# A change to a kernel

A Trainium2 kernel in Tile for eight cores. Each change is traced through the code before it is run; then its result is given, and at the end why.

## The inputs

From the reference program:

~~~python
D_MODEL = 1024
BATCH = 1
SEQ = 512
DEPTH = 1
HEAD_DIM = 64
MOBA_HEADS = 8
MOBA_BLOCK = 256
MOBA_TOPK = 3
SWA_Q_HEADS = 8
SWA_KV_HEADS = 2
SWA_WINDOW = 128
N_REL_BUCKETS = 32
REL_MAX_DISTANCE = 2048
D_FF = 4 * D_MODEL
Q_CHUNK = 128
NORM_EPS = 1e-6
MOBA_WIDTH = MOBA_HEADS * HEAD_DIM
SWA_Q_WIDTH = SWA_Q_HEADS * HEAD_DIM
SWA_KV_WIDTH = SWA_KV_HEADS * HEAD_DIM
N_ATTN_HEADS = MOBA_HEADS + SWA_Q_HEADS
IN_WIDTH = 3 * MOBA_WIDTH + SWA_Q_WIDTH + 2 * SWA_KV_WIDTH + 2 * D_MODEL
kernel_name = "hybrid_moba_swa_gated_block"
_drawn_inputs = setup_float32
def setup_float32(seed: int = 0) -> dict:
    key = jax.random.key(0)
    ks = jax.random.split(key, 20)
    f32 = jnp.float32
    nrm = lambda k, shape, s: jax.random.normal(k, shape, f32) * s
    return {
        "x": nrm(ks[0], (BATCH, SEQ, D_MODEL), 1.0),
        "rel_bias": nrm(ks[1], (N_REL_BUCKETS, N_ATTN_HEADS), 0.5),
        "g_mix": 1.0 + nrm(ks[2], (DEPTH, D_MODEL), 0.02),
        "w_in": nrm(ks[3], (DEPTH, D_MODEL, IN_WIDTH), D_MODEL ** -0.5),
        "b_gate": nrm(ks[4], (DEPTH, 2 * D_MODEL), 0.02),
        "q_norm_a": 1.0 + nrm(ks[5], (DEPTH, HEAD_DIM), 0.02),
        "k_norm_a": 1.0 + nrm(ks[6], (DEPTH, HEAD_DIM), 0.02),
        "q_norm_b": 1.0 + nrm(ks[7], (DEPTH, HEAD_DIM), 0.02),
        "k_norm_b": 1.0 + nrm(ks[8], (DEPTH, HEAD_DIM), 0.02),
        "sinks": nrm(ks[9], (DEPTH, SWA_Q_HEADS), 0.5),
        "w_branch_a": nrm(ks[10], (DEPTH, MOBA_WIDTH, D_MODEL), MOBA_WIDTH ** -0.5),
        "w_branch_b": nrm(ks[11], (DEPTH, SWA_Q_WIDTH, D_MODEL), SWA_Q_WIDTH ** -0.5),
        "w_out": nrm(ks[12], (DEPTH, D_MODEL, D_MODEL), D_MODEL ** -0.5),
        "g_ffn": 1.0 + nrm(ks[13], (DEPTH, D_MODEL), 0.02),
        "w_ff1": nrm(ks[14], (DEPTH, D_MODEL, D_FF), D_MODEL ** -0.5),
        "w_ff2": nrm(ks[15], (DEPTH, D_FF, D_MODEL), D_FF ** -0.5),
    }
def setup_float32(seed=0):
    import zlib
    import numpy as np
    out = dict(_drawn_inputs(seed))
    spreads = {}
    factors = {'g_mix': 8.0,
     'b_gate': 8.0,
     'q_norm_a': 8.0,
     'k_norm_a': 8.0,
     'q_norm_b': 8.0,
     'k_norm_b': 8.0,
     'sinks': 29.841,
     'g_ffn': 8.669}
    for name, (base, spread) in spreads.items():
        noise = np.random.default_rng([zlib.crc32(name.encode()), seed]).standard_normal(out[name].shape)
        drawn = base * np.exp(spread * noise) if base else spread * noise
        out[name] = __import__('jax').numpy.asarray(drawn.astype(out[name].dtype))
    for name, factor in factors.items():
        out[name] = (out[name] * factor).astype(out[name].dtype)
    return out
def setup_inputs():
    return {k: jnp.asarray(v).astype(jnp.bfloat16) for k, v in setup_float32(0).items()}
~~~

## The kernel

This version passes the check below. Parts that the changes do not touch are left out, as marked.

~~~python
import numpy as np
import ml_dtypes
from concourse import mybir, bass
from concourse.libnrt import PhysicalAddress, get_dma_mask_from_physical, logical_to_physical_core_id
BF = mybir.dt.bfloat16
F16 = mybir.dt.float16
F32 = mybir.dt.float32
ACTF = mybir.ActivationFunctionType
ALU = mybir.AluOpType
NEG = -1e30
EPS = 1e-6
def input_shard_spec():
    return {
        "w_branch_a": (None, None, "hbm"),
        "w_branch_b": (None, None, "hbm"),
        "w_out": (None, "hbm", None),
        "w_ff1": (None, None, ("core_b", "hbm")),
        "w_ff2": (None, ("core_b", "hbm"), None),
    }
def peers(arm):
    lg = arm.logical
    base = lg - lg % 8
    return lg % 8, [PhysicalAddress.from_phys(logical_to_physical_core_id((base + r) % 128, arm.node_id_4, trn_type="TRN2")) for r in range(8)]
def split_masks(me, dsts, per):
    taken = 0
    order = sorted(range(len(dsts)), key=lambda i: bin(get_dma_mask_from_physical(me, dsts[i])).count("1"))
    masks = [0] * len(dsts)
    for i in order:
        free = get_dma_mask_from_physical(me, dsts[i]) & ~taken
        es = [e for e in range(16) if free >> e & 1][:per]
        assert len(es) == per
        m = sum(1 << e for e in es)
        taken |= m
        masks[i] = m
    return masks
def bucket(d):
    n = np.maximum(d, 0)
    nf = np.maximum(n, 1).astype(np.float32)
    large = 16 + (np.log(nf / np.float32(16)) / np.float32(np.log(2048 / 16)) * np.float32(16)).astype(np.int32)
    large = np.minimum(large, 31)
    return np.where(n < 16, n, large)
def host_consts():
    oh = np.zeros((33, 1024), np.float32)
    for n in range(640):
        d = 511 - n
        if d >= 0:
            oh[bucket(np.array(d)), n] = 1
        else:
            oh[32, n] = NEG
    for n in range(384):
        d = 255 - n
        if 0 <= d < 128:
# ... lines 53 to 64 stand in the diff
    nc = tc.nc
    out = outs[0]
    oh_np, c_np = host_consts()
    oh_d = nc.inline_tensor(oh_np, name="onehot_c")
    c_d = nc.inline_tensor(c_np, name="ident_c")
    w_in = ins["w_in"]
    x = ins["x"]
    POOL = [mybir.EngineType.Pool]
    def after(a, b):
        tc.add_manual_dep(a.ins, b.ins.name, mybir.DependencyInfo(mybir.DependencyClass.Sync, mybir.DependencyReason.DATA), reason="load order")
    with tc.sbuf_pool(name="sb", bufs=1) as sb, tc.sbuf_pool(name="rot", bufs=3) as rot, \
            tc.psum_pool(name="pt", bufs=2) as p_t, tc.psum_pool(name="pq", bufs=2) as p_q, \
            tc.psum_pool(name="pl", bufs=3) as p_l, tc.psum_pool(name="pv", bufs=1) as p_v, \
            tc.manual_schedule():
        pools = {"t": p_t, "q": p_q, "l": p_l, "v": p_v}
        def ps(tag, dt=F32, shape=(128, 512)):
# ... lines 81 to 87 stand in the diff
        RB = sbt([128, 3, 1024], BF, "RB")
        OG = sbt([128, 4, 1024], BF, "OG")
        eps = sbt([128, 1], F32, "eps")
        tbl = sbt([33, 2], BF, "tbl")
        warm = sbt([128, 512], BF, "warm")
# ... lines 93 to 99 stand in the diff
        wqkv = sbt([128, 8, 3, 128], BF, "wqkv")
        wg = sbt([128, 8, 256], BF, "wg")
        x_own = sbt([128, 1024], BF, "x_own")
        wA = sbt([128, 4, 512], BF, "wA")
        wB = sbt([128, 4, 512], BF, "wB")
        wo = sbt([128, 4, 1024], BF, "wo")
        w1 = sbt([128, 8, 1024], BF, "w1")
        w2 = sbt([128, 8, 1024], BF, "w2")
        id16 = sbt([128, 128], F16, "id16")
        ones = sbt([128, 1], BF, "ones")
        u = sbt([1, 1024], BF, "u")
        idb = cst[:, 0, :]
        J = cst[:, 1, :]
# ... lines 113 to 143 stand in the diff
                nc.tensor.matmul(hp[:], lhsT=warm[:, 0:128], rhs=warm[:], start=True, stop=True)
        heat(5)
# ... lines 146 to 205 stand in the diff
            def sq(h):
                sqs[h] = rot.tile([128, 512], BF, name="sq")
# ... lines 208 to 217 stand in the diff
                nc.vector.scalar_tensor_tensor(kh[:, c], qk[h][:, 256:512], kn, lgs[h][:, 256:512], ALU.mult, ALU.mult)
                nc.vector.scalar_tensor_tensor(qh[:, c], qk[h][:, 0:256], qn[:], lgs[h][:, 0:256], ALU.mult, ALU.mult)
            gps = [None, None]
# ... lines 221 to 231 stand in the diff
                t = T()
                t.i, t.br, t.lo = i, br, 64 * br
                t.k0 = 0 if br == 0 else max(0, i - 1) * 128
                t.n = (i + 1) * 128 - t.k0
                t.ext = t.n + br
                return t
            def Lmm(t):
                t.L = ps("l")
                bias = TA[:, (3 - t.i) * 128:512] if t.br == 0 else TB[:, 256 - t.n:257]
                nc.tensor.matmul(t.L[:, 0:t.ext], lhsT=J, rhs=bias, start=True, stop=False, skip_group_check=True)
                nc.tensor.matmul(t.L[:, 0:t.n], lhsT=qh[t.lo:t.lo + 64, t.i * 128:(t.i + 1) * 128], rhs=kh[t.lo:t.lo + 64, t.k0:t.k0 + t.n], start=False, stop=True, skip_group_check=True)
            def mx(t):
                t.nm = rot.tile([128, 1], F32, name="nm", bufs=4)
                nc.vector.reduce_max(t.nm[:], t.L[:, 0:t.ext], axis=mybir.AxisListType.X, negate=True)
            def ex(t):
                t.P = rot.tile([128, 512], F16, name="P", bufs=4)
                t.l = rot.tile([128, 1], F32, name="l", bufs=4)
                nc.scalar.activation(t.P[:, 0:t.ext], t.L[:, 0:t.ext], ACTF.Exp, bias=t.nm[:], accum_out=t.l[:])
            def dgn(t):
# ... lines 251 to 257 stand in the diff
                    nc.tensor.matmul(t.pt[:, kb * 128:(kb + 1) * 128], lhsT=t.P[:, kb * 128:(kb + 1) * 128], rhs=t.dg[:], start=True, stop=True)
            def pte(t):
                t.PT = rot.tile([128, 512], F16, name="PT")
                if t.br == 0:
                    nc.vector.tensor_copy(t.PT[:, 0:t.n], t.pt[:, 0:t.n])
                else:
                    nc.scalar.copy(t.PT[:, 0:t.n], t.pt[:, 0:t.n])
            yps = [None, None]
            def pvm(t):
                h = t.i // 2
                if yps[h] is None:
                    yps[h] = ps("v")
                c = (t.i % 2) * 256 + t.br * 128
                nb = t.n // 128
                for kb in range(nb):
                    nc.tensor.matmul(yps[h][0:64, c:c + 128], lhsT=V[:, t.k0 // 128 + kb, t.lo:t.lo + 64], rhs=t.PT[:, kb * 128:(kb + 1) * 128], start=(kb == 0), stop=(kb == nb - 1), skip_group_check=True)
            def yev(i):
                h = i // 2
                c = (i % 2) * 256
                return nc.scalar.copy(yT[:, i, :, :].rearrange("p a b -> p (a b)"), yps[h][0:64, c:c + 256])
# ... lines 278 to 299 stand in the diff
            for t in range(2):
                nc.sync.dma_start(out=wo[:, :, t * 512:(t + 1) * 512], in_=ins["w_out"][0, :, t * 512:(t + 1) * 512].rearrange("(t p) c -> p t c", p=128))
            nc.sync.dma_start(out=x_own[:], in_=x[0, bass.ds((pid // 2) * 128, 128), :])
# ... lines 303 to 362 stand in the diff
                if n - 3 >= 1 and n - 3 < 8:
                    ptm(ts[n - 3])
# ... lines 365 to 400 stand in the diff
            Ap = ps("q")
            Bp = ps("q")
            ta = sbt([128, 4, 128], BF, "ta")
            tb = sbt([128, 4, 128], BF, "tb")
            for g in range(2):
                sl = slice(2 * g, 2 * g + 2)
                for (W, P_, bi, tt) in ((wA, Ap, 0, ta), (wB, Bp, 1, tb)):
# ... lines 408 to 414 stand in the diff
            for kk in range(2):
                for j in range(8):
                    for k in (2 * kk, 2 * kk + 1):
                        nc.tensor.matmul(x1p[j // 4][:, (j % 4) * 128:(j % 4 + 1) * 128], lhsT=wo[:, k, j * 128:(j + 1) * 128], rhs=mT[:, k, :], start=(k == 0 and j % 4 == 0), stop=True, skip_group_check=True)
            for g in range(2):
                if g == 0:
                    nc.scalar.copy(XS[:, 0:4, :].rearrange("p a b -> p (a b)"), x1p[g][:])
                else:
                    nc.vector.tensor_copy(XS[:, 4:8, :].rearrange("p a b -> p (a b)"), x1p[g][:])
                sl = slice(4 * g, 4 * g + 4)
                for arm in tc.SwitchCoreId(POOL, n=512):
                    r, p_ = peers(arm)
                    me = p_[r].phys
                    q = p_[r ^ 1]
                    tcc.remote_dma_fused([bass.RemoteDMATransfer(dma_engine_mask=get_dma_mask_from_physical(me, q.phys), src=bass.Src(XS[:, sl, :]),
                        dst=bass.Dst(XR[:, sl, :], rid=q.rid, pnc=q.pnc, write_sem=S[2 + 10 * g].sem))])
                    tcc.wait_inc(S[2 + 10 * g], bin(get_dma_mask_from_physical(q.phys, me)).count("1"), acquire=[XR[:, sl, :]])
            heat(3)
            for j in range(8):
                nc.tensor.matmul(x1p[j // 4][:, (j % 4) * 128:(j % 4 + 1) * 128], lhsT=x_own[:, j * 128:(j + 1) * 128], rhs=idb, start=False, stop=True, skip_group_check=True)
            x1b = sbt([128, 8, 128], BF, "x1b")
            sq2 = sbt([128, 8, 128], BF, "sq2")
            for g in range(2):
                sl = slice(g * 4, g * 4 + 4)
                nc.vector.tensor_tensor(x1b[:, sl, :], x1p[g][:].rearrange("p (a b) -> p a b", a=4), XR[:, sl, :], ALU.add)
                for k in range(g * 4, g * 4 + 4):
                    if g == 0:
                        nc.scalar.activation(H2[:, 0, k, :], x1b[:, k, :], ACTF.Copy, scale=vt[:, k:k + 1])
                    else:
                        lh = nc.vector.tensor_scalar(H2[:, 0, k, :], x1b[:, k, :], vt[:, k:k + 1], None, ALU.mult)
            for arm in tc.SwitchCoreId(POOL, n=512):
                r, p_ = peers(arm)
                me = p_[r].phys
                q = p_[r ^ 2]
                tcc.remote_dma_fused([bass.RemoteDMATransfer(dma_engine_mask=get_dma_mask_from_physical(me, q.phys), src=bass.Src(H2[:, 0]),
                    dst=bass.Dst(H2[:, 1], rid=q.rid, pnc=q.pnc, write_sem=S[3].sem))])
                tcc.wait_inc(S[3], bin(get_dma_mask_from_physical(q.phys, me)).count("1"), acquire=[H2[:, 1]])
            for f in range(4):
                d = nc.sync.dma_start(out=w2[:, :, f * 256:(f + 1) * 256], in_=ins["w_ff2"][0, :, f * 256:(f + 1) * 256].rearrange("(t p) c -> p t c", p=128))
                after(d, lh)
            nc.gpsimd.tensor_tensor(sq2[:], x1b[:], x1b[:], ALU.mult)
            gT = sbt([128, 8, 2, 128], BF, "gT")
            r2 = sbt([128, 1], F32, "r2")
            x1r = sbt([128, 1024], BF, "x1r")
            for sl in range(2):
                for f in range(2):
                    zp = ps("t")
                    for k in range(8):
                        for ft in range(4):
                            c0 = f * 512 + ft * 128
                            nc.tensor.matmul(zp[:, ft * 128:(ft + 1) * 128], lhsT=w1[:, k, c0:c0 + 128], rhs=H2[:, sl, k, :], start=(k == 0 and ft == 0), stop=True, skip_group_check=True)
                    zr = rot.tile([128, 4, 128], BF, name="zr")
                    nc.scalar.activation(zr[:].rearrange("p a b -> p (a b)"), zp[:], ACTF.Relu)
                    nc.vector.tensor_tensor(gT[:, f * 4:f * 4 + 4, sl, :], zr[:], zr[:], ALU.mult)
                    if f == 0 and sl == 1:
                        sp = ps("v")
                        for k in range(8):
                            nc.tensor.matmul(sp[:, 0:1], lhsT=sq2[:, k, :], rhs=ones[:], start=(k == 0), stop=(k == 7))
                        nc.vector.tensor_scalar(r2[:], sp[:, 0:1], EPS, None, ALU.add)
                        nc.vector.reciprocal(r2[:], r2[:])
                        xrp = ps("v", BF, (128, 8, 128))
                        for k in range(8):
                            nc.tensor.transpose(xrp[:, k, :], x1b[:, k, :], idb)
                        nc.scalar.copy(x1r[:], xrp[:].rearrange("p a b -> p (a b)"))
            SB = sbt([128, 2, 1024], BF, "SB")
            base = sbt([128, 1024], F32, "base")
            sm = sbt([128, 1024], BF, "sm")
            FIN = sbt([128, 1024], BF, "FIN")
            def ffn2(c):
                cs = slice(c * 256, c * 256 + 256)
                for sl in (1, 0):
                    pp = ps("q" if sl else "l")
                    for f in range(8):
                        nc.tensor.matmul(pp[:, 0:256], lhsT=gT[:, f, sl, :], rhs=w2[:, f, cs], start=(f == 0), stop=(f == 7))
                    nc.scalar.copy(SB[:, sl, cs], pp[:, 0:256])
                nc.vector.scalar_tensor_tensor(base[:, cs], pp[:, 0:256], r2[:], x1r[:, cs], ALU.mult, ALU.add)
                for arm in tc.SwitchCoreId(POOL, n=512):
                    r, p_ = peers(arm)
                    me = p_[r].phys
                    ts = []
                    qs = [r ^ 1, r ^ 2, r ^ 3]
                    ms = split_masks(me, [p_[q].phys for q in qs], 5)
                    for j, q in enumerate(qs):
                        o = (q % 2) * 64
                        ts.append(bass.RemoteDMATransfer(dma_engine_mask=ms[j], src=bass.Src(SB[o:o + 64, 0 if j == 0 else 1, cs]),
                            dst=bass.Dst(RB[o:o + 64, j, cs], rid=p_[q].rid, pnc=p_[q].pnc, write_sem=S[4 + c].sem)))
                    tcc.remote_dma_fused(ts)
                tcc.wait_inc(S[4 + c], 15, acquire=[RB[:, :, cs]])
            def fin(c):
                cs = slice(c * 256, c * 256 + 256)
                nc.vector.tensor_tensor(sm[:, cs], RB[:, 0, cs], RB[:, 1, cs], ALU.add)
                nc.vector.tensor_tensor(sm[:, cs], sm[:, cs], RB[:, 2, cs], ALU.add)
                nc.vector.scalar_tensor_tensor(FIN[:, cs], sm[:, cs], r2[:], base[:, cs], ALU.mult, ALU.add)
                for arm in tc.SwitchCoreId(POOL, n=512):
                    r, p_ = peers(arm)
                    me = p_[r].phys
                    o = (r % 2) * 64
                    tcc.remote_dma_fused([bass.RemoteDMATransfer(dma_engine_mask=get_dma_mask_from_physical(me, p_[0].phys), src=bass.Src(FIN[o:o + 64, cs]),
                        dst=bass.Dst(OG[o:o + 64, r // 2, cs], rid=p_[0].rid, pnc=p_[0].pnc, write_sem=S[8 + c].sem))])
                    if r == 0:
                        tot = sum(bin(get_dma_mask_from_physical(p_[s].phys, p_[0].phys)).count("1") for s in range(8))
                        tcc.wait_inc(S[8 + c], tot, acquire=[OG[:, :, cs]])
                nc.sync.dma_start(out=out[0, :, cs].rearrange("(q p) c -> p q c", p=128), in_=OG[:, :, cs], cond=(pid == 0))
# ... lines 518 to 525 left out
~~~

## The check

Each version is built for the chip and then run in the instruction-level simulator with its race detector on. The run must end, and the outputs must be finite and agree with the reference within bounds. A version can fail by a data race, a semaphore race, a deadlock, NaN or inf, wrong values, a read of memory that it has not written, or a refusal by the build. The simulator fills memory that was never written with NaN and refuses most reads of bytes that still belong to an earlier tile. Tile gives a tile its slot at its first write; tiles of one tag take their slots in the order in which the code first writes them, while other ready work may be reordered; a deadlock over slots is found when the kernel is built.

## Change 1, to the kernel above

~~~diff
--- before.py
+++ after.py
@@ -53,12 +53,17 @@
             oh[bucket(np.array(d)), 640 + n] = 1
         else:
             oh[32, 640 + n] = NEG
-    c = np.zeros((128, 3, 128), np.float32)
+    c = np.zeros((128, 4, 128), np.float32)
+    c[:, 3] = np.eye(128) * (EPS / 1024)
     c[:, 0] = np.eye(128)
     c[:, 1] = np.eye(128)[::-1]
     c[:64, 2, :64] = 1 / 64
     c[64:, 2, 64:] = 1 / 64
-    return oh.astype(ml_dtypes.bfloat16), c.reshape(128, 384).astype(ml_dtypes.bfloat16)
+    return oh.astype(ml_dtypes.bfloat16), c.reshape(128, 512).astype(ml_dtypes.bfloat16)
+def ydma(me, a, b):
+    n = min(bin(get_dma_mask_from_physical(me, d)).count("1") for d in (a, b))
+    both = bin(get_dma_mask_from_physical(me, a) | get_dma_mask_from_physical(me, b)).count("1")
+    return min(n, both // 2)
 def p2p(arm_pa, dst_pa):
     return get_dma_mask_from_physical(arm_pa, dst_pa)
 def kernel(tc, ins, outs):
@@ -81,7 +86,7 @@
             return pools[tag].tile(list(shape), dt, tag=tag, name="ps_" + tag)
         def sbt(shape, dt, nm):
             return sb.tile(list(shape), dt, name=nm)
-        GT = sbt([128, 2, 4, 128], BF, "GT")
+        GT = sbt([128, 2, 4, 128], F16, "GT")
         Y = sbt([128, 4, 2, 128], BF, "Y")
         XR = sbt([128, 8, 128], BF, "XR")
         H2 = sbt([128, 2, 8, 128], BF, "H2")
@@ -93,7 +98,7 @@
         TB = sbt([128, 257], BF, "TB")
         TA = sbt([128, 512], BF, "TA")
         xt = [sbt([128, 1024], BF, f"xt{i}") for i in range(4)]
-        cst = sbt([128, 3, 128], BF, "cst")
+        cst = sbt([128, 4, 128], BF, "cst")
         oh = sbt([33, 1024], BF, "oh")
         vec = sbt([12, 128], BF, "vec")
         vgm = sbt([8, 128], BF, "vgm")
@@ -113,31 +118,40 @@
         bo = cst[:, 2, :]
         nc.vector.memset(warm[:], 0.0)
         nc.vector.memset(eps[:], EPS)
+        eps2 = sbt([128, 1], F32, "eps2")
+        nc.vector.memset(eps2[:], EPS * EPS)
+        lnh = sbt([128, 1], F32, "lnh")
+        nc.vector.memset(lnh[:], float(np.log(0.5)))
         nc.vector.memset(tbl[:], 1.0)
         nc.vector.memset(ones[:], 1.0 / 1024)
-        nc.vector.memset(RB[:], 0.0)
-        nc.scalar.dma_start(out=cst[:], in_=c_d[:, :].rearrange("p (a b) -> p a b", a=3))
-        for i in range(4):
+        nc.scalar.dma_start(out=cst[:], in_=c_d[:, :].rearrange("p (a b) -> p a b", a=4))
+        nc.scalar.dma_start(out=vgm[:], in_=ins["g_mix"][0, :].rearrange("(t p) -> t p", p=128))
+        nc.scalar.preload_act_table_set("natural_log_exp_and_others")
+        def ldx(i):
             nc.sync.dma_start(out=xt[i][:], in_=x[0, i * 128:(i + 1) * 128, :])
-        nc.scalar.dma_start(out=vgm[:], in_=ins["g_mix"][0, :].rearrange("(t p) -> t p", p=128))
-        nc.scalar.dma_start(out=oh[:], in_=oh_d[:, :])
-        nc.scalar.preload_act_table_set("natural_log_exp_and_others")
+        ldx(0)
+        ldx(1)
+        pid = nc.sync.partition_id()
+        nc.gpsimd.dma_start(out=oh[:], in_=oh_d[:, :])
         pp = nc.gpsimd.partition_id()
         nc.gpsimd.dma_start(out=tbl[0:32, :], in_=ins["rel_bias"][:, :].rearrange("b (c h) -> b c h", c=2)[:, :, bass.ds(pp, 1)].rearrange("b c h -> b (c h)"))
         nc.gpsimd.dma_start(out=vec[10:11, 0:64], in_=ins["q_norm_a"][:, :])
         nc.gpsimd.dma_start(out=vec[10:11, 64:128], in_=ins["q_norm_b"][:, :])
         nc.gpsimd.dma_start(out=vec[11:12, 0:64], in_=ins["k_norm_a"][:, :])
         nc.gpsimd.dma_start(out=vec[11:12, 64:128], in_=ins["k_norm_b"][:, :])
-        nc.gpsimd.dma_start(out=TB[:, 256:257], in_=ins["sinks"][:, bass.ds(pp, 1)].to_broadcast([128, 1]))
         nc.gpsimd.dma_start(out=vec[8:10, :], in_=ins["b_gate"][0, bass.ds(pp * 256, 256)].rearrange("(b p) -> b p", p=128))
         nc.gpsimd.dma_start(out=vec[0:8, :], in_=ins["g_ffn"][0, :].rearrange("(t p) -> t p", p=128))
-        pid = nc.sync.partition_id()
+        nc.gpsimd.dma_start(out=TB[:, 256:257], in_=ins["sinks"][:, bass.ds(pp, 1)].to_broadcast([128, 1]))
         def wcols(off, n):
             return w_in[0, :, bass.ds(off, n)].rearrange("(t p) c -> p t c", p=128)
         nc.sync.dma_start(out=wqkv[:, :, 1, 0:64], in_=wcols(512 + pid * 64, 64))
         nc.sync.dma_start(out=wqkv[:, :, 1, 64:128], in_=wcols(2048 + (pid // 4) * 64, 64))
         nc.sync.dma_start(out=wqkv[:, :, 0, 0:64], in_=wcols(pid * 64, 64))
         nc.sync.dma_start(out=wqkv[:, :, 0, 64:128], in_=wcols(1536 + pid * 64, 64))
+        ldx(2)
+        ldx(3)
+        nc.sync.dma_start(out=wqkv[:, :, 2, 0:64], in_=wcols(1024 + pid * 64, 64))
+        nc.sync.dma_start(out=wqkv[:, :, 2, 64:128], in_=wcols(2176 + (pid // 4) * 64, 64))
         def heat(n):
             hp = ps("v")
             for i in range(n):
@@ -146,60 +160,59 @@
         nc.vector.tensor_copy(id16[:], idb)
         with tc.collective(replica_groups=[list(range(8))], shared_outs=[GT[:], Y[:], XR[:], H2[:, 1], RB[:], OG[:]], sems=13) as tcc:
             S = tcc.sems
-            hT = sbt([128, 8, 512], F16, "hT")
+            hT = sbt([128, 8, 512], BF, "hT")
+            wq = sbt([128, 8, 3, 128], F16, "wq")
+            wgs = sbt([128, 8, 256], F16, "wgs")
             qh = sbt([128, 512], F16, "qh")
             kh = sbt([128, 512], F16, "kh")
             V = sbt([128, 4, 128], BF, "V")
-            gsb = sbt([128, 4, 2, 128], BF, "gsb")
+            gsb = sbt([128, 4, 2, 128], F16, "gsb")
             yT = sbt([64, 4, 2, 128], BF, "yT")
             gm = sbt([128, 8], F32, "gm")
             vt = sbt([128, 12], F32, "vt")
             hbg = sbt([128, 2], F32, "hbg")
             qn = sbt([128, 1], F32, "qn")
             kn = vt[:, 11:12]
-            rr = [sbt([128, 1], F32, f"rr{i}") for i in range(4)]
-            ss = [sbt([128, 1], F32, f"ss{i}") for i in range(4)]
-            hs = [sbt([128, 1024], F16, f"hs{i}") for i in range(4)]
+            ss = sbt([128, 4], F32, "ss")
+            ssB = sbt([128, 4, 128], BF, "ssB")
+            onesw = sbt([128, 128], F16, "onesw")
+            lr = sbt([128, 4], F32, "lr")
+            rr = sbt([128, 4], F32, "rr")
+            rh = sbt([128, 4], F32, "rh")
+            rB = sbt([128, 4, 128], F16, "rB")
+            R = sbt([128, 512], F32, "R")
+            nc.vector.memset(onesw[:], 1.0)
             def stat(i, eng):
                 junk = rot.tile([128, 1024], BF, name="junk")
                 if eng == "a":
-                    nc.scalar.activation(junk[:], xt[i][:], ACTF.Square, accum_out=ss[i][:])
+                    nc.scalar.activation(junk[:], xt[i][:], ACTF.Square, accum_out=ss[:, i:i + 1])
                 else:
-                    nc.vector.scalar_tensor_tensor(junk[:], xt[i][:], 1.0, xt[i][:], ALU.mult, ALU.mult, accum_out=ss[i][:])
-            def rs(i):
-                nc.scalar.activation(rr[i][:], ss[i][:], ACTF.Ln, bias=eps[:], scale=1.0 / 1024)
-                nc.scalar.activation(rr[i][:], rr[i][:], ACTF.Exp, scale=-0.5)
-            def scl(i, eng):
-                if eng == "v":
-                    nc.vector.tensor_scalar(hs[i][:], xt[i][:], rr[i][:], None, ALU.mult)
-                else:
-                    nc.gpsimd.tensor_scalar(hs[i][:], xt[i][:], rr[i][:], 1.0, ALU.mult, ALU.mult)
+                    nc.vector.scalar_tensor_tensor(junk[:], xt[i][:], 1.0, xt[i][:], ALU.mult, ALU.mult, accum_out=ss[:, i:i + 1])
+            def spread(i):
+                nc.gpsimd.tensor_scalar(ssB[:, i, :], onesw[:], ss[:, i:i + 1], 1.0, ALU.mult, ALU.mult)
             tps = [None] * 4
             def trans(i):
-                tps[i] = ps("t", F16, (128, 8, 128))
+                tps[i] = ps("t", BF, (128, 8, 128))
                 for k in range(8):
-                    nc.tensor.transpose(tps[i][:, k, :], hs[i][:, k * 128:(k + 1) * 128], id16[:])
+                    nc.tensor.transpose(tps[i][:, k, :], xt[i][:, k * 128:(k + 1) * 128], idb)
             def evac(i, k0, k1, eng):
                 c = slice(i * 128, (i + 1) * 128)
-                if eng == "v":
-                    nc.vector.tensor_tensor(hT[:, k0:k1, c], tps[i][:, k0:k1, :], gm[:, k0:k1].unsqueeze(2).to_broadcast([128, k1 - k0, 128]), ALU.mult)
-                else:
-                    for k in range(k0, k1):
-                        nc.scalar.activation(hT[:, k, c], tps[i][:, k, :], ACTF.Copy, scale=gm[:, k:k + 1])
+                (nc.vector.tensor_copy if eng == "v" else nc.scalar.copy)(hT[:, k0:k1, c], tps[i][:, k0:k1, :])
             qk = [None, None]
-            def proj(h, s):
-                if qk[h] is None:
-                    qk[h] = ps("q")
+            def proj(h):
+                qk[h] = ps("q")
                 for k in range(8):
-                    nc.tensor.matmul(qk[h][:, s * 256:(s + 1) * 256], lhsT=wqkv[:, k, s, :], rhs=hT[:, k, h * 256:h * 256 + 256], start=(k == 0), stop=(k == 7), skip_group_check=True)
+                    for s in (1, 0):
+                        nc.tensor.matmul(qk[h][:, s * 256:(s + 1) * 256], lhsT=wq[:, k, s, :], rhs=hT[:, k, h * 256:h * 256 + 256], start=(k == 0 and s == 1), stop=True, skip_group_check=True)
             def vproj(h):
                 vp = ps("v")
                 for i in range(2):
                     for k in range(8):
-                        nc.tensor.matmul(vp[:, i * 128:(i + 1) * 128], lhsT=hT[:, k, (2 * h + i) * 128:(2 * h + i + 1) * 128], rhs=wqkv[:, k, 2, :], start=(k == 0), stop=(k == 7))
+                        nc.tensor.matmul(vp[:, i * 128:(i + 1) * 128], lhsT=hT[:, k, (2 * h + i) * 128:(2 * h + i + 1) * 128], rhs=wq[:, k, 2, :], start=(k == 0), stop=(k == 7))
                 return vp
             def vevac(h, vp):
-                nc.scalar.copy(V[:, 2 * h:2 * h + 2, :].rearrange("p a b -> p (a b)"), vp[:, 0:256])
+                for i in range(2):
+                    nc.scalar.activation(V[:, 2 * h + i, :], vp[:, i * 128:(i + 1) * 128], ACTF.Copy, scale=rh[:, 2 * h + i:2 * h + i + 1])
             sqs = [None, None]
             s2s = [None, None]
             lgs = [None, None]
@@ -208,10 +221,14 @@
                 nc.scalar.activation(sqs[h][:], qk[h][:], ACTF.Square)
             def s2(h):
                 s2s[h] = ps("l")
-                nc.tensor.matmul(s2s[h][:], lhsT=bo, rhs=sqs[h][:], start=True, stop=True)
+                nc.tensor.matmul(s2s[h][:], lhsT=bo, rhs=sqs[h][:], start=True, stop=False, skip_group_check=True)
+                for s in range(2):
+                    for i in range(2):
+                        c = s * 256 + i * 128
+                        nc.tensor.matmul(s2s[h][:, c:c + 128], lhsT=ssB[:, 2 * h + i, :], rhs=cst[:, 3, :], start=False, stop=True, skip_group_check=True)
             def lnexp(h):
                 lgs[h] = rot.tile([128, 512], F32, name="lg")
-                nc.scalar.activation(lgs[h][:], s2s[h][:], ACTF.Ln, bias=eps[:])
+                nc.scalar.activation(lgs[h][:], s2s[h][:], ACTF.Ln, bias=eps2[:])
                 return nc.scalar.activation(lgs[h][:], lgs[h][:], ACTF.Exp, scale=-0.5)
             def qkn(h):
                 c = slice(h * 256, h * 256 + 256)
@@ -221,11 +238,13 @@
             def gmm(b):
                 gps[b] = ps("q")
                 for k in range(8):
-                    nc.tensor.matmul(gps[b][:], lhsT=wg[:, k, b * 128:(b + 1) * 128], rhs=hT[:, k, :], start=(k == 0), stop=(k == 7))
+                    nc.tensor.matmul(gps[b][:], lhsT=wgs[:, k, b * 128:(b + 1) * 128], rhs=hT[:, k, :], start=(k == 0), stop=(k == 7))
+            gzs = [None, None]
+            def gmul(b):
+                gzs[b] = rot.tile([128, 512], F32, name="gz")
+                nc.vector.tensor_tensor(gzs[b][:], gps[b][:], R[:], ALU.mult)
             def gact(b):
-                ge = rot.tile([128, 512], F32, name="ge")
-                nc.scalar.activation(ge[:], gps[b][:], ACTF.Tanh, bias=hbg[:, b:b + 1], scale=0.5)
-                nc.gpsimd.tensor_scalar(gsb[:, :, b, :], ge[:].rearrange("p (a b) -> p a b", a=4), 0.5, 0.5, ALU.mult, ALU.add)
+                nc.scalar.activation(gsb[:, :, b, :], gzs[b][:].rearrange("p (a b) -> p a b", a=4), ACTF.Tanh, bias=hbg[:, b:b + 1], scale=0.5)
             class T:
                 pass
             def tile_(i, br):
@@ -251,7 +270,10 @@
                 t.rl = rot.tile([128, 1], F32, name="rl", bufs=4)
                 nc.vector.reciprocal(t.rl[:], t.l[:])
                 t.dg = rot.tile([128, 128], F16, name="dg", bufs=4)
-                nc.gpsimd.tensor_scalar(t.dg[:], id16[:], t.rl[:], 1.0, ALU.mult, ALU.mult)
+                if t.i < 2:
+                    nc.gpsimd.tensor_scalar(t.dg[:], id16[:], t.rl[:], 1.0, ALU.mult, ALU.mult)
+                else:
+                    nc.vector.tensor_scalar(t.dg[:], id16[:], t.rl[:], None, ALU.mult)
             def ptm(t):
                 t.pt = ps("t")
                 for kb in range(t.n // 128):
@@ -278,22 +300,24 @@
             gp0 = ps("v")
             nc.tensor.matmul(gp0[:, 0:8], lhsT=vgm[:], rhs=cst[0:8, 0, 0:8], start=True, stop=True)
             nc.vector.tensor_copy(gm[:], gp0[:, 0:8])
+            trans(0)
+            heat(2)
             stat(0, "a")
-            rs(0)
+            evac(0, 0, 8, "v")
+            trans(1)
             u0 = ps("q")
             nc.tensor.matmul(u0[0:1, :], lhsT=tbl[:, 0:1], rhs=oh[:, 0:512], start=True, stop=True)
             u1 = ps("q")
             nc.tensor.matmul(u1[0:1, 0:128], lhsT=tbl[:, 0:1], rhs=oh[:, 512:640], start=True, stop=True)
             nc.tensor.matmul(u1[0:1, 128:512], lhsT=tbl[:, 1:2], rhs=oh[:, 640:1024], start=True, stop=True)
-            stat(1, "v")
-            scl(0, "v")
-            nc.vector.tensor_copy(u[:, 0:512], u0[0:1, :])
+            heat(4)
+            stat(1, "a")
+            evac(1, 0, 8, "v")
+            nc.scalar.copy(u[:, 0:512], u0[0:1, :])
             nc.scalar.copy(u[:, 512:1024], u1[0:1, :])
             ua = u[:, :]
             nc.sync.dma_start(out=TA[:], in_=bass.AP(ua.tensor, ua.offset, [list(ua.ap[0]), [1, 128], [1, 512]]))
             nc.sync.dma_start(out=TB[:, 0:256], in_=bass.AP(ua.tensor, ua.offset + 640, [list(ua.ap[0]), [1, 128], [1, 256]]))
-            nc.sync.dma_start(out=wqkv[:, :, 2, 0:64], in_=wcols(1024 + pid * 64, 64))
-            nc.sync.dma_start(out=wqkv[:, :, 2, 64:128], in_=wcols(2176 + (pid // 4) * 64, 64))
             nc.sync.dma_start(out=wg[:], in_=wcols(2304 + pid * 256, 256))
             nc.sync.dma_start(out=wA[:], in_=ins["w_branch_a"][0].rearrange("(t p) c -> p t c", p=128))
             nc.sync.dma_start(out=wB[:], in_=ins["w_branch_b"][0].rearrange("(t p) c -> p t c", p=128))
@@ -303,60 +327,77 @@
             def ld1(f, hh):
                 return nc.sync.dma_start(out=w1[:, hh * 4:hh * 4 + 4, f * 512:(f + 1) * 512], in_=ins["w_ff1"][0, hh * 512:(hh + 1) * 512, f * 512:(f + 1) * 512].rearrange("(t p) c -> p t c", p=128))
             ld1(0, 0)
-            rs(1)
-            heat(2)
-            trans(0)
-            scl(1, "v")
+            spread(0)
+            spread(1)
+            for k in range(8):
+                nc.vector.tensor_scalar(wq[:, k, 0:2, :], wqkv[:, k, 0:2, :], gm[:, k:k + 1], None, ALU.mult)
+            proj(0)
             stat(2, "a")
-            evac(0, 0, 8, "v")
-            trans(1)
-            rs(2)
-            stat(3, "a")
-            scl(2, "p")
-            evac(1, 0, 6, "v")
-            evac(1, 6, 8, "a")
-            rs(3)
-            scl(3, "v")
+            sq(0)
             trans(2)
-            vps = ps("v")
-            nc.tensor.matmul(vps[:, 0:12], lhsT=vec[:], rhs=cst[0:12, 0, 0:12], start=True, stop=True)
-            proj(0, 1)
             evac(2, 0, 8, "v")
+            s2(0)
             trans(3)
             evac(3, 0, 4, "v")
             evac(3, 4, 8, "a")
+            lnexp(0)
+            vps = ps("v")
+            nc.tensor.matmul(vps[:, 0:12], lhsT=vec[:], rhs=cst[0:12, 0, 0:12], start=True, stop=True)
             nc.vector.tensor_copy(vt[:], vps[:, 0:12])
             nc.vector.tensor_scalar(qn[:], vt[:, 10:11], 0.125, None, ALU.mult)
             nc.vector.tensor_scalar(hbg[:], vt[:, 8:10], 0.5, None, ALU.mult)
-            proj(0, 0)
-            sq(0)
-            proj(1, 1)
-            s2(0)
-            lnexp(0)
-            proj(1, 0)
+            stat(3, "v")
+            spread(2)
+            spread(3)
+            for k in range(8):
+                nc.gpsimd.tensor_scalar(wq[:, k, 2, :], wqkv[:, k, 2, :], gm[:, k:k + 1], 1.0, ALU.mult, ALU.mult)
+            proj(1)
             sq(1)
-            vp0 = vproj(0)
+            qkn(0)
             s2(1)
-            vevac(0, vp0)
-            lastexp = lnexp(1)
-            gmm(0)
-            qkn(0)
+            lnexp(1)
+            nc.scalar.activation(lr[:], ss[:], ACTF.Ln, bias=eps[:], scale=1.0 / 1024)
+            nc.scalar.activation(rr[:], lr[:], ACTF.Exp, scale=-0.5)
+            lastexp = nc.scalar.activation(rh[:], lr[:], ACTF.Exp, scale=-0.5, bias=lnh[:])
             pre = nc.scalar.preload_act_table_set("exp_and_others")
             after(pre, lastexp)
             ts = [tile_(0, 0), tile_(0, 1), tile_(1, 0), tile_(1, 1), tile_(3, 0), tile_(3, 1), tile_(2, 0), tile_(2, 1)]
             Lmm(ts[0]); mx(ts[0])
             Lmm(ts[1]); mx(ts[1])
+            vp0 = vproj(0)
+            vevac(0, vp0)
+            qkn(1)
+            for k in range(4):
+                nc.vector.tensor_scalar(wgs[:, k, :], wg[:, k, :], gm[:, k:k + 1], None, ALU.mult)
+            for k in range(4, 8):
+                nc.gpsimd.tensor_scalar(wgs[:, k, :], wg[:, k, :], gm[:, k:k + 1], 1.0, ALU.mult, ALU.mult)
+            ex(ts[0])
+            Lmm(ts[2]); mx(ts[2])
+            dgn(ts[0])
+            ex(ts[1])
+            dgn(ts[1])
             vp1 = vproj(1)
-            ex(ts[0]); dgn(ts[0])
-            Lmm(ts[2]); mx(ts[2])
-            qkn(1)
-            ex(ts[1]); dgn(ts[1])
-            gact(0)
             vevac(1, vp1)
+            for i in range(4):
+                nc.gpsimd.tensor_scalar(rB[:, i, :], onesw[:], rr[:, i:i + 1], 1.0, ALU.mult, ALU.mult)
+            gmm(0)
+            ptm(ts[0]); pte(ts[0])
             Lmm(ts[3]); mx(ts[3])
-            gmm(1)
-            ptm(ts[0]); pte(ts[0])
             ex(ts[2]); dgn(ts[2])
+            rp = ps("v")
+            for i in range(4):
+                nc.tensor.matmul(rp[:, i * 128:(i + 1) * 128], lhsT=rB[:, i, :], rhs=id16[:], start=True, stop=True)
+            nc.scalar.copy(R[:], rp[:])
+            gmul(0)
+            def sendy(i):
+                for arm in tc.SwitchCoreId(POOL, n=512):
+                    r, p_ = peers(arm)
+                    me = p_[r].phys
+                    dl = [2 * i, 2 * i + 1]
+                    n = ydma(me, p_[dl[0]].phys, p_[dl[1]].phys)
+                    ms = split_masks(me, [p_[d].phys for d in dl], n)
+                    tcc.remote_dma_fused([bass.RemoteDMATransfer(dma_engine_mask=ms[j], src=bass.Src(yT[:, i, :, :]),
+                        dst=bass.Dst(Y[(r % 2) * 64:(r % 2) * 64 + 64, r // 2, :, :], rid=p_[d].rid, pnc=p_[d].pnc, write_sem=S[1].sem)) for j, d in enumerate(dl)])
             for n in range(4, 11):
                 if n < 8:
                     Lmm(ts[n]); mx(ts[n])
@@ -365,36 +406,41 @@
                 if n - 1 < 8:
                     ex(ts[n - 1])
                     dgn(ts[n - 1])
+                if n == 4:
+                    gmm(1)
+                    gact(0)
                 if n == 5:
+                    gmul(1)
                     gact(1)
+                    for arm in tc.SwitchCoreId(POOL, n=512):
+                        r, p_ = peers(arm)
+                        me = p_[r].phys
+                        dl = [d for d in range(8) if d % 2 == (r % 4) // 2]
+                        ms = split_masks(me, [p_[d].phys for d in dl], 4)
+                        tcc.remote_dma_fused([bass.RemoteDMATransfer(dma_engine_mask=ms[j], src=bass.Src(gsb[:, d // 2, :, :]),
+                            dst=bass.Dst(GT[:, r // 4, 2 * (r % 2):2 * (r % 2) + 2, :], rid=p_[d].rid, pnc=p_[d].pnc, write_sem=S[0].sem)) for j, d in enumerate(dl)])
                 if n - 3 < 8:
                     pte(ts[n - 3])
                 pvm(ts[n - 4])
                 if n - 4 == 1:
                     yev(0)
+                    sendy(0)
                 if n - 4 == 3:
                     yev(1)
+                    sendy(1)
                 if n - 4 == 5:
                     yev(3)
+                    sendy(3)
             pvm(ts[7])
             ev = yev(2)
+            sendy(2)
             heat(6)
-            def a2a_gates(arm):
+            tcc.wait_inc(S[0], 16, acquire=[GT[:]])
+            for arm in tc.SwitchCoreId(POOL, n=512):
                 r, p_ = peers(arm)
-                me = p_[r].phys
-                dl = [d for d in range(8) if d % 2 == (r % 4) // 2]
-                ms = split_masks(me, [p_[d].phys for d in dl], 4)
-                tcc.remote_dma_fused([bass.RemoteDMATransfer(dma_engine_mask=ms[j], src=bass.Src(gsb[:, d // 2, :, :]),
-                    dst=bass.Dst(GT[:, r // 4, 2 * (r % 2):2 * (r % 2) + 2, :], rid=p_[d].rid, pnc=p_[d].pnc, write_sem=S[0].sem)) for j, d in enumerate(dl)])
-            for arm in tc.SwitchCoreId(POOL, n=512):
-                a2a_gates(arm)
-                r, p_ = peers(arm)
-                me = p_[r].phys
-                ms = split_masks(me, [p_[d].phys for d in range(8)], 2)
-                tcc.remote_dma_fused([bass.RemoteDMATransfer(dma_engine_mask=ms[d], src=bass.Src(yT[:, d // 2, :, :]),
-                    dst=bass.Dst(Y[(r % 2) * 64:(r % 2) * 64 + 64, r // 2, :, :], rid=p_[d].rid, pnc=p_[d].pnc, write_sem=S[1].sem)) for d in range(8)])
-            tcc.wait_inc(S[0], 16, acquire=[GT[:]])
-            tcc.wait_inc(S[1], 16, acquire=[Y[:]])
+                a0, b0 = r - r % 2, r - r % 2 + 1
+                tot = sum(ydma(p_[q].phys, p_[a0].phys, p_[b0].phys) for q in range(8))
+                tcc.wait_inc(S[1], tot, acquire=[Y[:]])
             for (f, hh) in ((0, 1), (1, 0), (1, 1)):
                 after(ld1(f, hh), ev)
             mT = sbt([128, 4, 128], BF, "mT")
@@ -408,7 +454,7 @@
                     for j in (2 * g, 2 * g + 1):
                         for t in range(4):
                             nc.tensor.matmul(P_[:, j * 128:(j + 1) * 128], lhsT=W[:, t, j * 128:(j + 1) * 128], rhs=Y[:, t, bi, :], start=(t == 0), stop=(t == 3))
-                    nc.vector.tensor_tensor(tt[:, sl, :], P_[:, g * 256:g * 256 + 256].rearrange("p (a b) -> p a b", a=2), GT[:, bi, sl, :], ALU.mult)
+                    nc.vector.scalar_tensor_tensor(tt[:, sl, :], GT[:, bi, sl, :], 1.0, P_[:, g * 256:g * 256 + 256].rearrange("p (a b) -> p a b", a=2), ALU.add, ALU.mult)
                 nc.vector.tensor_tensor(mT[:, sl, :], ta[:, sl, :], tb[:, sl, :], ALU.add)
             x1p = [ps("l"), ps("l")]
             XS = sbt([128, 8, 128], BF, "XS")
~~~

### Trace

1. The diff in order.
   - `c` and `cst` grow to four planes; plane 3 is `np.eye(128) * (EPS / 1024)`. `ydma` is new.
   - `GT` and `gsb` become F16.
   - `eps2` and `lnh` are added, `nc.vector.memset(RB[:], 0.0)` is removed, and the loads are reordered.
   - `hT` becomes BF and holds raw x transposed. `wq`, `wgs`, `ssB`, `onesw`, `lr`, `rh`, `rB` and `R` are new; `hs` goes.
   - `proj`, `s2`, `vevac` and the gate path are rewritten on tags q, l and v.
   - `dgn` moves to the vector engine for i at or above 2.
   - The Y exchange becomes four `sendy` calls on S[1], and the gate product becomes `scalar_tensor_tensor`.

2. Constants: c is (128, 4, 128), reshaped to 512 columns and loaded with `a=4`. The slices `cst[0:8, 0, 0:8]` and `cst[0:12, 0, 0:12]` still hit plane 0. The sizes agree.

3. Does the norm algebra hold with unscaled x? `s2` forms mean(q²) through `bo`, then adds `ssB` times plane 3. Output [m, n] is the sum over p of ss[p]·I[p, n]·EPS/1024, so ss[n]·EPS/1024. The bias `eps2` adds EPS². The old form q·r/sqrt(mean(q²)r² + EPS), with 1/r² = ss/1024 + EPS, reduces to exactly this. In PSUM, the `bo` matmul with start=True writes all 512 columns, and the four later ones with start=False find the bits set and add.

4. `proj`: one start at k=0, s=1 (columns 256 to 511). At k=0, s=0 the bits of columns 0 to 255 are clear, so that matmul overwrites; k=1 to 7 add. The Trainium skill states this add-or-overwrite rule and says the clear covers the whole bank, so one start is the right count.

5. Gates and V: `rh` = exp(-0.5·lr + ln 0.5), half of r, scales V, so both branch products are halved. (GT + 1)·P with GT = tanh(0.5z) then gives sigmoid times the full branch. `R` comes from `rB` against `id16`: out[m, n] = rr[n], right per token. `gz` = gps·R, then Tanh with scale 0.5 and bias `hbg`. The product reads GT from SBUF and P_ from PSUM, one PSUM operand. The values are right.

6. New names, first reads: `ss[:, 0:2]` is written by `stat(0)` and `stat(1)` before `spread(0)` and `spread(1)`; columns 2 and 3 before `spread(2)`, `spread(3)` and the Ln over all four. `wq[:, k, 0:2]` precedes `proj(0)`; `wq[:, k, 2]` precedes `vproj(0)`; `wgs` precedes `gmm(0)`. `qn` and `vt` precede `qkn(0)`. `onesw` is set at its declaration. GpSimd touches no PSUM here: `spread`, `rB`, `wq` and `wgs` are all SBUF.

7. Slots. Tag v (one slot): `gp0` is read by the `gm` copy before `heat(2)`; `vps` by the `vt` copy; `vp0` and `vp1` by `vevac`; `rp` by the `R` copy; then `yps[0]` at n=4. `yps[0]` is last read by `yev(1)` at n=7, and `yps[1]` is first written at n=8. Tag q: u0, u1, qk0, qk1, gps0, gps1; `gmm(0)` needs `qkn(0)` done and `gmm(1)` needs `qkn(1)`, both earlier in the code. Tag l: s2s0, s2s1, L0 fill three; L1 follows `lnexp(0)`, L2 follows `lnexp(1)`, L3 follows `ex(ts[0])`. No cycle appears.

8. Semaphores. S[0]: four senders with four engines each give 16, the waited value. S[1]: receiver r is addressed once by each q, in the call i = r // 2, with n = `ydma(q, a0, b0)` engines; the wait sums the same function over q. Could `split_masks` assert in `sendy`? For nested or equal masks, min(n, both // 2) leaves enough engines. The masks themselves are not printed, so a partial overlap in an awkward order stays open.

9. Y coverage: sender r writes 64 partitions at (r % 2)·64, plane r // 2; eight senders cover all 128×4. `yT[:, 3]` is sent after `yev(3)` and `yT[:, 2]` after `yev(2)`. Full coverage.

10. What did the removed `memset(RB)` cover? `ffn2` writes `RB[o:o + 64, j, cs]` with `o = (q % 2) * 64`, q being the receiver. Receiver 0 gets partitions 0 to 63 for j = 0, 1, 2 from its three senders; receiver 1 gets 64 to 127. For every sender of a given receiver o is the same, so on core 0 partitions 64 to 127 of `RB` are never the target of any transfer, in any of the four c.

11. Who reads them? `fin` runs `nc.vector.tensor_tensor(sm[:, cs], RB[:, 0, cs], RB[:, 1, cs], ALU.add)` over all 128 partitions, then adds `RB[:, 2, cs]`. Before the change the other half held zeros. Does any printed line write it now? The added memsets are `eps2`, `lnh` and `onesw`; none names `RB`. `acquire=[RB[:, :, cs]]` orders the read but moves no data. Lines 518 to 525 are not shown, but they follow the definition of `fin`; the memset stood at the start of the kernel and its removal is explicit.

12. Consequence: 64 partitions of `RB` hold the simulator's NaN fill when `fin(0)` reads them. If that read were let through, the NaN would go through `sm` into the unused half of `FIN`. Only `FIN[o:o + 64, cs]` is sent, so `out` itself would stay finite; the fault is the read, on every core and every schedule.

13. The certain finding is the full-height read of half-written `RB` in `fin`, met on the first call. The open mask question in step 8 is only possible and concerns unseen values. A pass would need the simulator to tolerate unwritten bytes that never reach the output. The forecast is a failure at the read of never-written memory, with the NaN it carries as the closest alternative label.

Verdict before the run: it reads memory that it has not written, or goes out of bounds (chance of passing: 9 in 100).

### Result

The version read memory that it had not written, or went out of bounds.

~~~text
concourse.bass_interp.WorkerFailure: Worker process crashed during simulation: 3 (exit code 1), 6 (exit code 1)
Worker 3 raised RuntimeError: Attempt to read data for sbuf tensor RB_118 (id: 10) accessed memory that's partially uninitialized
(The other workers' errors are in this exception's `raised`, and on stderr.)
~~~

## Trying a fix

Steps 10 and 11 found this fault: the message's `RB_118` is the tile `RB`, partially uninitialized where `fin` reads it, and the deleted `nc.vector.memset(RB[:], 0.0)` set it off. The written half varies by core, so restoring that line before the collective suits every core.

~~~diff
--- before.py
+++ after.py
@@ -125,4 +125,5 @@
         nc.vector.memset(tbl[:], 1.0)
         nc.vector.memset(ones[:], 1.0 / 1024)
+        nc.vector.memset(RB[:], 0.0)
         nc.scalar.dma_start(out=cst[:], in_=c_d[:, :].rearrange("p (a b) -> p a b", a=4))
         nc.scalar.dma_start(out=vgm[:], in_=ins["g_mix"][0, :].rearrange("(t p) -> t p", p=128))
~~~

The memset defines all 128 partitions and three planes of `RB` before the collective opens, in the place where the passing version had it, so `fin` finds zeros in the unsent half. It adds no tile and no count. Simulation began, so no `assert` in `split_masks` failed at the build. What remains open is a race around the four `sendy` calls or a value outside the bounds, which the stop could have hidden; both look unlikely. Chance of passing: 88 in 100.

The patched version passed the check.

The patched version passed, so the restored memset ends the uninitialized read, and neither a race nor a wrong value lay behind it; it was not run on a chip. The patch cures the fault by giving the unsent half of `RB` defined zeros. It gives up one part of the change, the saved memset. `fin` is another place to mend: its three vector instructions could all be limited to the half that each core receives. Limiting only the first two would leave the third reading unwritten rows of `sm`.

## Why change 1 failed

The rule that unwritten memory may as a rule not be read comes from the check and its message. Before the change, the memset at the start of the kernel gave both halves a value, whatever the receiver's parity. `acquire=[RB[:, :, cs]]` makes the read wait for the count and writes nothing.

On a chip, by the code, the stray half reaches only `sm` and `FIN` rows outside those sent. VectorE lanes are independent per partition by the Trainium skill, so the output would be untouched.

The trace in hindsight. The forecast was right. Steps 10 and 11 decided it, and both hold.

Step 8's doubt about `split_masks` rests on engine masks that are not printed. The patched version keeps `sendy` and `ydma` as they are, and it built and ran, so the assert does not fire for these eight cores. The calls of `fin` are not printed, and the message names the tile but not the reading line. `fin` is the only printed reader of `RB`, and the patch, whose one line writes `RB`, bears this out.

To carry over. When a change drops an initial memset of a buffer filled by remote writes, compare the partitions that the senders write on each receiver with the partitions that the readers take; a wait with `acquire=` covers order, not contents.
